# A change to a kernel

A Trainium2 kernel in Tile for eight cores. Each change is traced through the code before it is run; then its result is given, and at the end why.

## The inputs

From the reference program:

~~~python
D_MODEL = 1024
BATCH = 1
SEQ = 256
DEPTH = 2
D_RNN = D_MODEL
RG_HEADS = 4
RG_BLOCK = D_RNN // RG_HEADS
RG_CONV_WIDTH = 4
RG_C = 8.0
D_CONV = D_MODEL
CONV_KERNEL = 31
D_FF = D_MODEL * 7 // 2
N_EXPERTS = 8
TOP_K = 2
D_FF_EXPERT = D_MODEL * 7 // 2
RMS_EPS = 1e-6
LN_EPS = 1e-5
kernel_name = "hybrid_rglru_conformer_moe_trunk"
_drawn_inputs = setup_float32
def setup_float32(seed: int = 0) -> dict:
    key = jax.random.key(0)
    ks = jax.random.split(key, 32)
    f32 = jnp.float32
    n_even = (DEPTH + 1) // 2
    n_odd = DEPTH // 2
    def nrm(k, shape, fan_in):
        return jax.random.normal(k, shape, f32) * (fan_in ** -0.5)
    def small(k, shape, scale=0.02):
        return jax.random.normal(k, shape, f32) * scale
    u = jax.random.uniform(ks[11], (n_even, D_RNN), f32, minval=0.9, maxval=0.999)
    rec_lambda = jnp.log(u) - jnp.log1p(-u)
    return {
        "x": jax.random.normal(ks[0], (BATCH, SEQ, D_MODEL), f32),
        "norm_mix": 1.0 + small(ks[1], (DEPTH, D_MODEL)),
        "norm_ffn": 1.0 + small(ks[2], (DEPTH, D_MODEL)),
        "norm_out": 1.0 + small(ks[3], (D_MODEL,)),
        "rec_w_in": nrm(ks[4], (n_even, D_MODEL, 2 * D_RNN), D_MODEL),
        "rec_conv_w": nrm(ks[5], (n_even, RG_CONV_WIDTH, D_RNN), RG_CONV_WIDTH),
        "rec_conv_b": small(ks[6], (n_even, D_RNN)),
        "rec_gate_a_w": nrm(ks[7], (n_even, RG_HEADS, RG_BLOCK, RG_BLOCK), RG_BLOCK),
        "rec_gate_a_b": small(ks[8], (n_even, RG_HEADS, RG_BLOCK)),
        "rec_gate_x_w": nrm(ks[9], (n_even, RG_HEADS, RG_BLOCK, RG_BLOCK), RG_BLOCK),
        "rec_gate_x_b": small(ks[10], (n_even, RG_HEADS, RG_BLOCK)),
        "rec_lambda": rec_lambda,
        "rec_w_out": nrm(ks[12], (n_even, D_RNN, D_MODEL), D_RNN),
        "ffn_w_gate_up": nrm(ks[13], (n_even, D_MODEL, 2 * D_FF), D_MODEL),
        "ffn_w_down": nrm(ks[14], (n_even, D_FF, D_MODEL), D_FF),
        "cnv_w_pw1": nrm(ks[15], (n_odd, D_MODEL, 2 * D_CONV), D_MODEL),
        "cnv_b_pw1": small(ks[16], (n_odd, 2 * D_CONV)),
        "cnv_dw_w": nrm(ks[17], (n_odd, CONV_KERNEL, D_CONV), CONV_KERNEL),
        "cnv_dw_b": small(ks[18], (n_odd, D_CONV)),
        "cnv_ln_g": 1.0 + small(ks[19], (n_odd, D_CONV)),
        "cnv_ln_b": small(ks[20], (n_odd, D_CONV)),
        "cnv_w_pw2": nrm(ks[21], (n_odd, D_CONV, D_MODEL), D_CONV),
        "cnv_b_pw2": small(ks[22], (n_odd, D_MODEL)),
        "moe_router": nrm(ks[23], (n_odd, D_MODEL, N_EXPERTS), D_MODEL),
        "moe_w_gate_up": nrm(ks[24], (n_odd, N_EXPERTS, D_MODEL, 2 * D_FF_EXPERT), D_MODEL),
        "moe_w_down": nrm(ks[25], (n_odd, N_EXPERTS, D_FF_EXPERT, D_MODEL), D_FF_EXPERT),
    }
def setup_float32(seed=0):
    import zlib
    import numpy as np
    out = dict(_drawn_inputs(seed))
    spreads = {}
    factors = {'norm_out': 27.07,
     'rec_gate_a_b': 8.0,
     'rec_gate_x_b': 8.0,
     'cnv_ln_b': 2.967,
     'cnv_b_pw1': 3.46,
     'cnv_dw_b': 2.718,
     'cnv_ln_g': 2.818}
    for name, (base, spread) in spreads.items():
        noise = np.random.default_rng([zlib.crc32(name.encode()), seed]).standard_normal(out[name].shape)
        drawn = base * np.exp(spread * noise) if base else spread * noise
        out[name] = __import__('jax').numpy.asarray(drawn.astype(out[name].dtype))
    for name, factor in factors.items():
        out[name] = (out[name] * factor).astype(out[name].dtype)
    return out
def setup_inputs():
    return {k: jnp.asarray(v).astype(jnp.bfloat16) for k, v in setup_float32(0).items()}
~~~

## The kernel

This version passes the check below. Parts that the changes do not touch are left out, as marked.

~~~python
import concourse.bass as bass
import concourse.tile as tile
from concourse import mybir, masks
BF = mybir.dt.bfloat16
FH = mybir.dt.float16
F32 = mybir.dt.float32
U32 = mybir.dt.uint32
I32 = mybir.dt.int32
A = mybir.AluOpType
ACT = mybir.ActivationFunctionType
ET = mybir.EngineType
PSUM = bass.MemoryType.PSUM
EIGHT = ("core_a", "core_b", "hbm")
HEAD = ("core_a", "core_b")
GROUPS = [list(range(8))]
P = 128
T = 256
CAP = 128
CAPS = (64, 72, 80, 88, 96, 104, 112, 120, 128)
FE = 3584
RMS_EPS = 1e-6
LN_EPS = 1e-5
def input_shard_spec():
    return {
        "rec_gate_a_w": (None, HEAD, None, "hbm"),
# ... lines 26 to 37 left out
    }
def kernel(tc, ins, outs):
    with tc.manual_schedule(engines={ET.PE, ET.DVE, ET.Activation, ET.Pool, ET.SP}):
        body(tc, ins, outs)
def body(tc, ins, outs):
    nc = tc.nc
    out = outs[0]
    V, G, S, PE, SP = nc.vector, nc.gpsimd, nc.scalar, nc.tensor, nc.sync
    def exchange(dst, src, repeat=None, rearrange=None):
        with tc.collective(replica_groups=GROUPS, shared_outs=[dst], sems=1) as cc:
            (recv,) = cc.sems
            inc = cc.remote_dma_broadcast_einops(dst, src, remote_sem=recv, repeat=repeat, rearrange=rearrange)
            cc.wait_inc(recv, inc, acquire=[dst])
    def exchange_stats(dst, src, sdst, ssrc):
        with tc.collective(replica_groups=GROUPS, shared_outs=[dst, sdst], sems=2) as cc:
            r0, r1 = cc.sems
            i0 = cc.remote_dma_broadcast_einops(dst, src, remote_sem=r0, repeat="R p f -> S p R f")
            i1 = cc.remote_dma_broadcast_einops(sdst, ssrc(), remote_sem=r1, repeat="R p f -> S p R f")
            cc.wait_inc(r0, i0, acquire=[dst])
            cc.wait_inc(r1, i1, acquire=[sdst])
    def load(out, in_, after=None):
        d = SP.dma_start(out=out, in_=in_)
        if after is not None:
            tc.add_manual_dep(d.ins, after.ins.name, mybir.DependencyInfo(mybir.DependencyClass.Sync, mybir.DependencyReason.DATA), reason="pace")
        return d
    with (
        tc.tile_pool(name="persist", bufs=1) as pool,
        tc.tile_pool(name="work", bufs=1) as work,
        tc.tile_pool(name="region", bufs=1) as region,
        tc.tile_pool(name="psum", bufs=1, space=PSUM) as psum,
    ):
        def ps(tag, dt=F32, n=512):
            return psum.tile([P, n], dt, name="ps_" + tag, tag=tag)
        def at(offset, shape, dt, name):
            return region.tile(shape, dt, name=name, tag=name, offset=offset)
        def slot(tag, shape, dt, name):
            return work.tile(shape, dt, name=name, tag=tag)
        xs = slot("slot0", [P, 2, 1024], BF, "xs")
        for k in range(2):
            load(xs[:, k, :], ins["x"][0, k * P:(k + 1) * P, :])
# ... lines 78 to 81 left out
        S.dma_start(out=rown[:], in_=ins["norm_mix"].rearrange("l (k p) -> (l k) p", p=P))
        ident = work.tile([P, P], BF, name="ident")
# ... lines 84 to 111 left out
        rt = work.tile([P, 8], BF, name="rt")
# ... lines 113 to 123 left out
        def load_bulk(n, after=None):
            for _ in range(n):
                kind, b, h, q = bulk.pop(0)
                if kind == "g":
                    if gu[b] is None:
                        gu[b] = pool.tile([P, 8, 2, 512], BF, name="gu%d" % b) if b < 6 else at(0, [P, 8, 2, 512], BF, "gu6")
                    load(gu[b][:, 2 * q:2 * q + 2, h, :], gsrc[:, 2 * q:2 * q + 2, h, b * 512:b * 512 + 512], after)
                else:
                    if wd[b] is None:
                        wd[b] = at((24576, 32768, 40960, 49152, 57344, 65536, 16384)[b], [P, 4, 1024], BF, "wd%d" % b)
                    load(wd[b][:, q, :], dsrc[:, 4 * b + q, :], after)
                after = None
        load_bulk(2)
        onesb = work.tile([P, P], BF, name="onesb")
        V.memset(onesb[:], 1.0)
        onesf = work.tile([P, P], F32, name="onesf")
        V.memset(onesf[:], 1.0)
        pw = ps("f")
        for _ in range(11):
            PE.matmul(pw[:, 0:P], lhsT=onesb[:], rhs=onesb[:], start=True, stop=True)
        mhalf = work.tile([P, 2], F32, name="mhalf")
        V.memset(mhalf[:], -0.5)
        identh = work.tile([P, P], FH, name="identh")
        V.tensor_copy(identh[:], ident[:])
        identf = work.tile([P, P], F32, name="identf")
        V.tensor_copy(identf[:], ident[:])
        ident4 = at(24064, [P, P], BF, "ident4")
        V.tensor_scalar(ident4[:], ident[:], 4.0, None, A.mult)
        upper = work.tile([P, P], BF, name="upper")
        G.affine_select(out=upper[:], in_=onesb[:], pattern=[[1, P]], compare_op=A.is_gt, fill=0.0, base=0, channel_multiplier=-1)
        iota = work.tile([P, CAP], FH, name="iota")
        G.iota(iota[:], [[1, CAP]], base=0, channel_multiplier=0, allow_small_or_imprecise_dtypes=True)
        G.dma_start(out=rowb[2:33, :], in_=ins["cnv_dw_w"][0])
# ... lines 157 to 159 left out
        limits = work.tile([1, len(CAPS)], F32, name="limits")
        for i, c in enumerate(CAPS):
            V.memset(limits[:, i:i + 1], float(c))
        invh = work.tile([P, P], FH, name="invh")
        V.memset(invh[:], 1.0 / 1024)
        invb = work.tile([P, P], BF, name="invb")
        V.memset(invb[:], 1.0 / 1024)
        fill = work.tile([P, T], BF, name="fill")
        V.memset(fill[:], 0.5)
        def warm(n, src=None, tag="f"):
            pw = ps(tag)
            src = fill[:] if src is None else src
            for _ in range(n):
                PE.matmul(pw[:, 0:T], lhsT=onesb[:] if src.dtype == BF else identh[:], rhs=src, start=True, stop=True)
        def rstd(dst, src, n, eps):
            V.tensor_scalar(dst, src, 1.0 / n, eps, A.mult, A.add)
            np_, w = dst.shape
            G.tensor_tensor(dst, dst, mhalf[:np_, :w], A.pow)
        def spread_diag(r2):
            dd = slot("dd", [P, 2, P], F32, "dd")
            for t in range(2):
                V.tensor_scalar(dd[:, t, :], identf[:], r2[:, t:t + 1], None, A.mult)
            return dd
        def spread(r2, name, o=None, dd=None):
            if dd is None:
                dd = spread_diag(r2)
            pb = ps("m")
            for t in range(2):
                PE.matmul(pb[:, t * P:t * P + P], lhsT=onesf[:], rhs=dd[:, t, :], start=True, stop=True)
            if o is None:
                return pb
            rb = at(o, [P, T], F32, "rb" + name)
            S.copy(rb[:], pb[:, 0:T])
            return (pb, rb) if name == "b" else rb
        veca = work.tile([P, 29], F32, name="veca")
        pv = ps("y0", BF, 1024)
        ss = work.tile([P, 2], F32, name="ss")
        rs = work.tile([P, 2], F32, name="rs")
        col = work.tile([P, 12], F32, name="col")
        junk = slot("slot4", [P, 2, 1024], BF, "junk")
        for t in range(2):
            S.activation(junk[:, t, :], xs[:, t, :], ACT.Square, accum_out=ss[:, t:t + 1])
        xT = slot("slot3", [P, 8, T], FH, "xT")
        pxs = [ps("g", BF, 1024), ps("u", BF, 1024)]
        for t in range(2):
            for k in range(8):
                PE.transpose(pxs[k // 4][:, (k % 4) * T + t * P:(k % 4) * T + t * P + P], xs[:, t, k * P:k * P + P], ident[:])
            if t == 0:
                PE.transpose(pv[:, 0:16], rown[:], ident[:16, :16])
                V.tensor_copy(veca[:, 13:29], pv[:, 0:16])
                for _ in range(4):
                    PE.matmul(pw[:, 0:P], lhsT=onesb[:], rhs=onesb[:], start=True, stop=True)
        pv1 = ps("y1", BF, 1024)
        def gain(k):
            src = pxs[k // 4][:, (k % 4) * T:(k % 4) * T + T]
            if k >= 4:
                S.activation(xT[:, k, :], src, ACT.Copy, scale=veca[:, 13 + k:14 + k])
            else:
                V.tensor_scalar(xT[:, k, :], src, veca[:, 13 + k:14 + k], None, A.mult)
        for k in range(8):
            gain(k)
            if k == 1:
                rstd(rs[:], ss[:], 1024, RMS_EPS)
        px0, px1, py = ps("g2"), ps("u2"), ps("f")
        for k in (0, 4, 1, 5, 2, 6, 3, 7):
            if k == 1:
                PE.transpose(pv1[:, 0:13], rowa[:], ident[:13, :13])
            PE.matmul(px0[:, 0:T], lhsT=wx[:, k, 0:P], rhs=xT[:, k, :], start=(k == 0), stop=(k == 7))
            PE.matmul(px1[:, 0:T], lhsT=wx[:, k, P:T], rhs=xT[:, k, :], start=(k == 0), stop=(k == 7))
        V.tensor_copy(veca[:, 0:13], pv1[:, 0:13])
        V.scalar_tensor_tensor(col[:, 0:1], veca[:, 12:13], -1.0, veca[:, 12:13], A.mult, A.min)
        dgr = at(38912, [P, 8, P], BF, "dgr")
# ... lines 232 to 290 left out
        V.tensor_tensor(yh[:], hs[:], ge2[:], A.mult)
        S.activation(col[:, 7:8], col[:, 0:1], ACT.Silu)
        yg = slot("slot2", [P, 8, T], FH, "yg")
        exchange(yg[:], yh[:], repeat="R p f -> S p R f")
        vecb = work.tile([P, 68], F32, name="vecb")
        pv2 = ps("m", BF, 1024)
# ... lines 297 to 299 left out
        hg = work.tile([P, 1], F32, name="hg")
        V.tensor_scalar(hg[:], vecb[:, 1:2], 0.5, None, A.mult)
        dgc = at(49152, [P, 31, P], BF, "dgc")
        def taps(a, b):
            for j in range(a, b):
                m = V.tensor_scalar(dgc[:, j, :], ident[:], vecb[:, 2 + j:3 + j], 0.5, A.mult, A.mult)
            return m
        m_p1 = taps(0, 3)
        taps(3, 11)
        wh = work.tile([P, 8], F32, name="wh")
# ... lines 310 to 312 left out
        for t in range(2):
            PE.matmul(ph[:, t * P:t * P + P], lhsT=xo[:, t, :], rhs=ident4[:], start=(t == 0), stop=False)
        for k in range(8):
            m = PE.matmul(ph[:, 0:T], lhsT=wout[:, k, :], rhs=yg[:, k, :], start=False, stop=(k == 7))
            if k == 0:
                m_e1 = m
        h1b = at(65536 + 6720, [P, T], FH, "h1b")
        S.activation(h1b[:], ph[:, 0:T], ACT.Copy, scale=0.25)
        h1g = slot("slot0", [P, 8, T], FH, "h1g")
        sg1 = work.tile([P, 8, 2], F32, name="sg1")
        sg2 = work.tile([P, 8, 2], F32, name="sg2")
        pace = []
        def token_squares(src, name):
            def make():
                sq = at(66560 if name == "1" else 67584, [P, T], BF, "sq" + name)
                S.activation(sq[:], src, ACT.Square)
                pst = ps("y0")
                for t in range(2):
                    PE.matmul(pst[:, t:t + 1], lhsT=sq[:, t * P:t * P + P], rhs=onesb[:, 0:1], start=True, stop=True)
                st = work.tile([P, 2], F32, name="st" + name)
                pace.append(V.tensor_copy(st[:], pst[:, 0:2]))
                return st[:]
            return make
        exchange_stats(h1g[:], h1b[:], sg1[:], token_squares(h1b[:], "1"))
        pw1 = at(57344, [P, 2, 8, P], BF, "pw1")
        psrc = ins["cnv_w_pw1"][0].rearrange("(k p) n -> p k n", p=P)
        fdn = at(40960, [P, 4, 1024], BF, "fdn")
# ... lines 340 to 344 left out
        def token_rstd(sg, name):
            r2 = work.tile([P, 2], F32, name="r2" + name)
            V.tensor_reduce(r2[:], sg[:].rearrange("p r t -> p t r"), mybir.AxisListType.X, A.add)
            rstd(r2[:], r2[:], 1024, RMS_EPS)
            return r2
        hn = slot("slot3", [P, 8, T], FH, "hn")
        for k in range(8):
            V.tensor_scalar(hn[:, k, :], h1g[:, k, :], vecb[:, 34 + k:35 + k], None, A.mult)
        r1 = token_rstd(sg1, "a")
        load(fdn[:, 2, :], fdsrc[:, 2, :], after=pace[0])
        load(fdn[0:64, 3, :], ins["ffn_w_down"][0, 384:448, :])
        load(pw1[:, 1], psrc[:, :, bass.ds(pid * P + 1024, P)])
        load(pw1[:, 0], psrc[:, :, bass.ds(pid * P, P)])
        pw2 = at(0, [P, 8, P], BF, "pw2")
        load(pw2[:], ins["cnv_w_pw2"][0].rearrange("(k p) n -> p k n", p=P)[:, :, bass.ds(pid * P, P)])
        g4 = at(22528, [4, T], BF, "g4")
        load(g4[:], ins["norm_out"].rearrange("(j f) -> j f", j=4))
        load_bulk(10)
        pf = [ps("g"), ps("g2"), ps("u"), ps("u2")]
        for i in range(4):
            for k in range(8):
                if i < 3:
                    for h in range(2):
                        PE.matmul(pf[i][:, h * T:h * T + T], lhsT=fgu[:, k, h, i * P:i * P + P], rhs=hn[:, k, :],
                                  start=(k == 0 and h == 0), stop=(k == 7 and h == 1))
                else:
                    for h in range(2):
                        PE.matmul(pf[3][64 * h:64 * h + 64, 0:T], lhsT=fgu[:, k, h, 384:448], rhs=hn[:, k, :], start=(k == 0), stop=(k == 7))
            if i == 0:
                rb1 = spread(r1, "a", 65536)
        taps(19, 23)
        blk = work.tile([P, P], F32, name="blk")
        b32 = work.tile([P, 32], F32, name="b32")
        V.tensor_reduce(b32[:], identf[:].rearrange("p (i c) -> p c i", i=4), mybir.AxisListType.X, A.add)
        V.tensor_scalar(blk[:].rearrange("p (j c) -> p j c", j=4), b32[:].unsqueeze(1).to_broadcast([P, 4, 32]), 1.0 / 1024, None, A.mult)
        fold = work.tile([P, 48], FH, name="fold")
        V.memset(fold[:], 0.0)
        comb = work.tile([P, 136], FH, name="comb")
        V.memset(comb[:], 0.0)
        with nc.allow_low_precision("exact: zeros and ones"):
            V.tensor_reduce(fold[:, 16:32], identf[:].rearrange("p (r c) -> p c r", r=8), mybir.AxisListType.X, A.add)
        V.tensor_copy(comb[:, 0:128].rearrange("p (t e) -> p t e", e=8)[:, :, 7], fold[:, 16:32])
        actf = at(61440, [P, 4, T], FH, "actf")
        gs = slot("slot5", [P, 4, T], F32, "gs")
        us = slot("slot2", [P, 4, T], F32, "us")
        for i in range(4):
            m = P if i < 3 else 64
            V.tensor_tensor(gs[0:m, i, :], pf[i][0:m, 0:T], rb1[0:m, :], A.mult)
            S.activation(gs[0:m, i, :], gs[0:m, i, :], ACT.Silu)
            usl = pf[i][:, T:2 * T] if i < 3 else pf[3][64:P, 0:T]
            V.tensor_tensor(us[0:m, i, :], usl, rb1[P - m:P, :], A.mult)
            V.tensor_tensor(actf[0:m, i, :], us[0:m, i, :], gs[0:m, i, :], A.mult)
        part = slot("slot4", [P, 8, T], FH, "part")
        pd = [ps("y0"), ps("y1"), ps("g"), ps("g2"), ps("u")]
        fdv = fdn[:].rearrange("p i (m q) -> p i q m", q=8)
        def fdown(q, i):
            m = P if i < 3 else 64
            bk = q // 2 if q < 7 else 4
            w = 2 if bk < 3 else 1
            PE.matmul(pd[bk][:, (q % w) * T:(q % w) * T + T], lhsT=fdv[0:m, i, q], rhs=actf[0:m, i, :],
                      start=(i == 0 and q % w == 0), stop=(i == 3 and q % w == w - 1))
# ... lines 406 to 416 left out
        for bk in range(3):
            o = part[:, 2 * bk:2 * bk + 2, :].rearrange("p a b -> p (a b)")
            if bk == 1:
                V.tensor_copy(o, pd[bk][:])
            else:
                S.copy(o, pd[bk][:])
        V.tensor_copy(part[:, 6, :], pd[3][:, 0:T])
        m_p3 = S.copy(part[:, 7, :], pd[4][:, 0:T])
        prt = slot("slot1", [P, 8, T], FH, "prt")
        with tc.collective(replica_groups=GROUPS, shared_outs=[prt[:]], sems=4) as cc:
            incs = [sum(cc.remote_dma_broadcast_einops(prt[:, q, :], part[:, q, :], remote_sem=cc.sems[i], rearrange="R (S t) f -> S (R t) f")
                        for q in (2 * i, 2 * i + 1)) for i in range(4)]
            for i in range(4):
                cc.wait_inc(cc.sems[i], incs[i], acquire=[prt[:, 2 * i:2 * i + 2, :]])
        s4 = at(70208, [4, 4, 32], BF, "s4")
        V.tensor_copy(s4[:], ident[0:4, 0:4].unsqueeze(2).to_broadcast([4, 4, 32]))
        pgg = ps("y0")
        PE.matmul(pgg[:, 0:T], lhsT=s4[:].rearrange("p a b -> p (a b)"), rhs=g4[:], start=True, stop=True)
        gfo = work.tile([P, T], BF, name="gfo")
        S.copy(gfo[:], pgg[:, 0:T])
        ph2 = ps("m")
        PE.matmul(ph2[:, 0:T], lhsT=identh[:], rhs=h1b[:], start=True, stop=False)
        for q in range(8):
            if q == 6:
                warm(5, part[:, 7, :])
            PE.matmul(ph2[:, 0:T], lhsT=comb[:, 7 - q:135 - q], rhs=prt[:, q, :], start=False, stop=(q == 7))
        h2b = at(65536 + 7232, [P, T], FH, "h2b")
        V.tensor_copy(h2b[:], ph2[:, 0:T])
        h2g = slot("slot2", [P, 8, T], FH, "h2g")
        exchange_stats(h2g[:], h2b[:], sg2[:], token_squares(ph2[:, 0:T], "2"))
        load_bulk(1, after=m_p3)
        warm(13, h2b[:])
        hn2 = slot("slot3", [P, 8, T], FH, "hn2")
        for k in range(8):
            if k == 1:
                r2 = token_rstd(sg2, "b")
            if k in (2, 4, 6):
                S.activation(hn2[:, k, :], h2g[:, k, :], ACT.Copy, scale=veca[:, 21 + k:22 + k])
            else:
                V.tensor_scalar(hn2[:, k, :], h2g[:, k, :], veca[:, 21 + k:22 + k], None, A.mult)
        dd2 = spread_diag(r2)
        load_bulk(12, after=pace[1])
        pvg, pvv = ps("g"), ps("u")
        for k in range(8):
            PE.matmul(pvg[:, 0:T], lhsT=pw1[:, 1, k, :], rhs=hn2[:, k, :], start=(k == 0), stop=(k == 7))
        def pvv_part(ks):
            for k in ks:
                PE.matmul(pvv[:, 0:T], lhsT=pw1[:, 0, k, :], rhs=hn2[:, k, :], start=(k == 0), stop=(k == 7))
        pvs = at(65536, [P, T], F32, "pvs")
        S.copy(pvs[:], pvg[:, 0:T])
        pvv_part(range(0, 3))
        pb2, rb2 = spread(r2, "b", 66560 + 2048, dd2)
        pvv_part(range(3, 8))
        warm(8)
        tg = at(66560, [P, T], F32, "tg")
        V.tensor_tensor(tg[:], pvs[:], pb2[:, 0:T], A.mult)
        S.activation(tg[:], tg[:], ACT.Tanh, scale=0.5, bias=hg[:])
        tv = slot("slot1", [P, T], F32, "tv")
        V.tensor_tensor(tv[:], pvv[:, 0:T], rb2[:], A.mult)
        V.tensor_scalar(tv[:], tv[:], vecb[:, 0:1], None, A.add)
        up = at(65536 + 4096, [P, 30 + T], FH, "up")
        V.memset(up[:, 0:30], 0.0)
        V.scalar_tensor_tensor(up[:, 30:], tg[:], 1.0, tv[:], A.add, A.mult)
        pcv = ps("y0")
        for j in range(23):
            PE.matmul(pcv[:, 0:T], lhsT=dgc[:, j, :], rhs=up[:, j:j + T], start=(j == 0), stop=False)
        cacc = [at(65536 + 2048 * (1 - i), [P, T], FH, "cacc%d" % i) for i in range(2)]
        for i in range(8):
            tap, acc = up[:, 23 + i:23 + i + T], cacc[i % 2][:]
            if i < 2:
                V.tensor_scalar(acc, tap, wh[:, i:i + 1], None, A.mult)
            else:
                V.scalar_tensor_tensor(acc, tap, wh[:, i:i + 1], acc, A.mult, A.add)
        for i in range(2):
            PE.matmul(pcv[:, 0:T], lhsT=identh[:], rhs=cacc[i][:], start=False, stop=(i == 1))
        uc = at(65024, [P, T], FH, "uc")
        m_uc = S.activation(uc[:], pcv[:, 0:T], ACT.Identity, bias=vecb[:, 33:34])
        ut = work.tile([P, 8, 32], FH, name="ut")
        exchange(ut[:], uc[:].rearrange("p (s t) -> p s t", s=8), rearrange="R p S f -> S p R f")
        load_bulk(5, after=m_uc)
        rtg = work.tile([P, 8], FH, name="rtg")
        V.tensor_scalar(rtg[:], rt[:], vecb[:, 67:68], None, A.mult)
        pidf = work.tile([P, 1], F32, name="pidf")
        V.tensor_copy(pidf[:], iota[:, bass.ds(pid, 1)])
        S.activation(col[:, 8:9], col[:, 11:12], ACT.Sqrt)
        warm(7, uc[:])
        pl, pq = ps("g"), ps("u")
# ... lines 504 to 508 left out
        S.activation(usq[:], un[:], ACT.Square)
        ug = slot("slot1", [P, 8, 32], F32, "ug")
        V.tensor_tensor(ug[:], un[:], vecb[:, 50:58].unsqueeze(2).to_broadcast([P, 8, 32]), A.mult)
        warm(8)
# ... lines 513 to 515 left out
        vr = work.tile([P, 2, 32], F32, name="vr")
        V.tensor_scalar(vr[:, 0, :], pq[:, 0:32], 1.0, LN_EPS, A.mult, A.add)
        S.activation(vr[:, 0, :], vr[:, 0, :], ACT.Sqrt)
        S.activation(col[:, 9:10], col[:, 0:1], ACT.Silu)
        V.reciprocal(vr[:, 1, :], vr[:, 0, :])
        V.tensor_tensor(ug[:], ug[:], vr[:, 1, :].unsqueeze(1).to_broadcast([P, 8, 32]), A.mult)
        V.tensor_tensor(ug[:], ug[:], vecb[:, 58:66].unsqueeze(2).to_broadcast([P, 8, 32]), A.add)
        sl = work.tile([P, 8, 32], FH, name="sl")
        m_sl = S.activation(sl[:], ug[:], ACT.Silu)
        slg = slot("slot5", [P, 8, T], FH, "slg")
        slf = sl[:].rearrange("p k t -> p (k t)")
        exchange(slg[:], slf, repeat="R p f -> S p R f")
        load_bulk(3, after=m_sl)
        ph3 = [ps("g2"), ps("u2")]
        hx = h2b[:].rearrange("p (s x t) -> p x s t", s=8, x=2)
        for x in range(2):
            PE.matmul(ph3[x][:, 0:P], lhsT=identh[:], rhs=hx[:, x], start=True, stop=False)
        warm(14, slf)
        slx = slg[:].rearrange("p r (k t) -> p r k t", k=8)
        h3c = work.tile([P, 2, P], FH, name="h3c")
        h3s = work.tile([P, 2, P], BF, name="h3s")
        for x in range(2):
            for k in range(8):
                PE.matmul(ph3[x][:, 0:P], lhsT=pw2[:, k, :], rhs=slx[:, :, k, 16 * x:16 * x + 16], start=False, stop=(k == 7))
        bias = vecb[:, 66:67]
        V.tensor_scalar(h3c[:, 0, :], ph3[0][:, 0:P], bias, None, A.add)
        S.activation(h3s[:, 0, :], h3c[:, 0, :], ACT.Square)
        V.tensor_scalar(h3c[:, 1, :], ph3[1][:, 0:P], bias, None, A.add)
        V.tensor_tensor(h3s[:, 1, :], h3c[:, 1, :], h3c[:, 1, :], A.mult)
        plg, ptr = ps("g"), ps("u", FH, 1024)
# ... lines 546 to 549 left out
        st9 = work.tile([P, 2, 9], F32, name="st9")
        V.tensor_copy(st9[:], plg[:, 0:32].rearrange("p (x c) -> p x c", x=2)[:, :, 0:9])
        h3r = work.tile([P, T], FH, name="h3r")
        m_p7 = S.copy(h3r[:], ptr[:, 0:T])
        ha = slot("slot0", [P, 8, 2, P], FH, "ha")
        haf = ha[:].rearrange("p r x c -> p r (x c)")
        sg9 = work.tile([P, 8, 18], F32, name="sg9")
        with tc.collective(replica_groups=GROUPS, shared_outs=[haf, sg9[:]], sems=2) as cc:
            rg, rh = cc.sems
            ginc = cc.remote_dma_broadcast_einops(sg9[:], st9[:].rearrange("p x c -> p (x c)"), remote_sem=rg, repeat="R p f -> S p R f")
            inc = cc.remote_dma_broadcast_einops(haf, h3r[:], remote_sem=rh, repeat="R p f -> S p R f")
            cc.wait_inc(rg, ginc, acquire=[sg9[:]])
            cc.wait_inc(rh, inc, acquire=[haf])
        load_bulk(len(bulk), after=m_p7)
        ownm = work.tile([P, 1], F32, name="ownm")
        V.tensor_reduce(ownm[:], identf[:, bass.ds(pid * 16, 16)], mybir.AxisListType.X, A.add)
        osel = work.tile([P, 2, 32], FH, name="osel")
        for x in range(2):
            V.tensor_scalar(osel[:, x, :], fold[:, 16 - 16 * x:48 - 16 * x], ownm[:], None, A.mult)
        warm(18, h3r[:])
        lg = work.tile([P, 2, 9], F32, name="lg")
        V.tensor_reduce(lg[:].rearrange("p x c -> p (x c)"), sg9[:].rearrange("p r c -> p c r"), mybir.AxisListType.X, A.add)
        r3 = work.tile([P, 2], F32, name="r3")
        rstd(r3[:], lg[:, :, 8], 1024, RMS_EPS)
        m8 = work.tile([P, 2, 8], F32, name="m8")
        i8 = work.tile([P, 2, 8], U32, name="i8")
# ... lines 576 to 579 left out
        eq = work.tile([P, 2, 2], F32, name="eq")
        V.tensor_copy(eq[:], i8[:, :, 0:2])
        V.tensor_scalar(eq[:], eq[:], pidf[:], None, A.is_equal)
        mk = work.tile([P, 2], BF, name="mk")
        V.tensor_tensor(mk[:], eq[:, :, 0], eq[:, :, 1], A.add)
        mr = work.tile([P, 2], F32, name="mr")
        V.tensor_tensor(mr[:], mk[:], r3[:], A.mult)
        df = work.tile([P, 2], F32, name="df")
        V.tensor_tensor(df[:], m8[:, :, 0], m8[:, :, 1], A.subtract)
        V.tensor_tensor(df[:], df[:], r3[:], A.mult)
        S.activation(df[:], df[:], ACT.Tanh, scale=0.5)
        pp = ps("m")
        PE.matmul(pp[:, 0:2], lhsT=upper[:], rhs=mk[:], start=True, stop=False)
        PE.matmul(pp[:, 1:2], lhsT=onesb[:], rhs=mk[:, 0:1], start=False, stop=False)
        for x in range(2):
            PE.matmul(pp[:, 2:3], lhsT=onesb[:], rhs=mk[:, x:x + 1], start=False, stop=(x == 1))
        warm(6)
        pos = work.tile([P, 3], F32, name="pos")
        V.tensor_copy(pos[:], pp[:, 0:3])
        hT = slot("slot3", [P, 8, CAP], FH, "hT")
        sel = work.tile([P, 2, CAP], FH, name="sel")
        selg = work.tile([P, 2, CAP], FH, name="selg")
        def select(dst, scale):
            for x in range(2):
                V.tensor_scalar(dst[:, x, :], iota[:], pos[:, x:x + 1], scale[:, x:x + 1], A.is_equal, A.mult)
        def gather():
            for h in range(2):
                for i in range(2):
                    c = 4 * h + 2 * i
                    pgt = ps((("g", "u"), ("f", "m"))[i][h])
                    for kk in range(2):
                        for x in range(2):
                            PE.matmul(pgt[:, kk * CAP:kk * CAP + CAP], lhsT=ha[:, c + kk, x, :], rhs=sel[:, x, :], start=(x == 0), stop=(x == 1))
                    if c:
                        V.tensor_tensor(hT[:, c:c + 2, :], pgt[:, 0:2 * CAP].rearrange("p (a b) -> p a b", a=2),
                                        vecb[:, 42 + c:44 + c].unsqueeze(2).to_broadcast([P, 2, CAP]), A.mult)
                    else:
                        for kk in range(2):
                            S.activation(hT[:, kk, :], pgt[:, kk * CAP:kk * CAP + CAP], ACT.Copy, scale=vecb[:, 42 + kk:43 + kk])
        select(sel, mr)
        over = work.tile([1, len(CAPS)], F32, name="over")
        V.tensor_scalar(over[:], limits[:], pos[0:1, 2:3], None, A.is_lt)
        arm = work.tile([1, 1], I32, name="arm")
        with nc.allow_low_precision("small integer"):
            V.tensor_reduce(arm[:], over[:], mybir.AxisListType.X, A.add)
        gather()
        gm = work.tile([P, 2], F32, name="gm")
        gd = work.tile([P, 2], F32, name="gd")
        V.tensor_tensor(gd[:], eq[:, :, 0], eq[:, :, 1], A.subtract)
        V.tensor_tensor(gd[:], gd[:], df[:], A.mult)
        V.tensor_tensor(gd[:], gd[:], mk[:], A.add)
        V.tensor_scalar(gm[:], gd[:], 0.5, None, A.mult)
        select(selg, gm)
        sgT = work.tile([P, 2, 2, P], FH, name="sgT")
        sgs = slot("slot5", [P, 2, 512], F32, "sgs")
        ye = slot("slot2", [P, 2, 1024], FH, "ye")
        yo = slot("slot4", [P, 2, 1024], FH, "yo")
        am = [work.tile([P, 512], FH, name="am%d" % i) for i in range(2)]
        def act(b, n, o):
            pgb = ps("g2" if b % 2 == 0 else "g")
            pub = ps("u2" if b % 2 == 0 else "u")
            for h, dst in ((0, pgb), (1, pub)):
                for i in range(4):
                    for k in range(8):
                        PE.matmul(dst[:, i * n:i * n + n], lhsT=gu[b][:, k, h, i * P:i * P + P], rhs=hT[:, k, 0:n], start=(k == 0), stop=(k == 7))
            yield
            S.activation(sgs[:, b % 2, 0:4 * n], pgb[:, 0:4 * n], ACT.Silu)
            V.tensor_tensor(am[b % 2][:, 0:4 * n], sgs[:, b % 2, 0:4 * n], pub[:, 0:4 * n], A.mult)
            yield
        def down(yp, b, n, order):
            for i, h in order:
                PE.matmul(yp[h][:], lhsT=am[b % 2][:, i * n:i * n + CAP], rhs=wd[b][:, i, h * 512:h * 512 + 512],
                          start=(b == 0 and i == 0), stop=(b == 6 and i == 3))
        def down_t(yt, b, n):
            for i in range(4):
                for c in range(8):
                    PE.matmul(yt[c // 4][:, (c % 4) * CAP:(c % 4) * CAP + n], lhsT=wd[b][:, i, c * P:c * P + P],
                              rhs=am[b % 2][:, i * (CAP if b == 1 else n):i * (CAP if b == 1 else n) + n],
                              start=(b == 1 and i == 0 and c % 4 == 0), stop=(b == 5 and i == 3 and c % 4 == 3))
        both = [(i, h) for i in range(4) for h in range(2)]
        def head(yp, o):
            V.memset(yo[:, 0, :], 0.0)
            a = act(0, CAP, o)
            next(a)
            psg = ps("f", FH, 1024)
            for x in range(2):
                PE.transpose(psg[:, x * P:x * P + P], selg[:, x, :], identh[:])
            next(a)
            a = act(1, CAP, o)
            next(a)
            down(yp, 0, CAP, both)
            V.tensor_copy(sgT[:, o, :, :], psg[:, 0:2 * P].rearrange("p (a b) -> p a b", a=2))
            next(a)
        def rest(yp, n, last, o):
            yt = [ps("f"), ps("m")]
            yts = yo[:, 0, :].rearrange("p (c n) -> p c n", c=8)
            for b in range(2, 7):
                a = act(b, n, o)
                next(a)
                if b == 6:
                    next(a)
                down_t(yt, b - 1, n)
                if b < 6:
                    next(a)
            for h, e in ((0, S.copy), (1, V.tensor_copy)):
                e(yts[:, 4 * h:4 * h + 4, 0:n], yt[h][:].rearrange("p (c n) -> p c n", c=4)[:, :, 0:n])
            def turn(h):
                for c in range(4):
                    PE.matmul(yp[h][:, c * P:c * P + P], lhsT=yts[:, 4 * h + c, :], rhs=identh[:], start=False, stop=False)
            down(yp, 6, n, [(0, 0), (1, 0), (2, 0), (0, 1), (1, 1)])
            turn(0)
            down(yp, 6, n, [(3, 0), (2, 1)])
            turn(1)
            down(yp, 6, n, [(3, 1)])
            S.copy(ye[0:n, o, 0:512], yp[0][0:n, :])
            V.tensor_copy(ye[0:n, o, 512:1024], yp[1][0:n, :])
            if last:
                scatter(n, o, 0)
                for x in range(2):
                    for j in range(4):
                        PE.matmul(yp[0][32 * j:32 * j + 32, 0:T], lhsT=osel[:, x, :], rhs=ha[:, 2 * j:2 * j + 2, x, :], start=(x == 0), stop=False)
                scatter(n, o, 1)
        def scatter(n, o, h):
            for x in range(2):
                po = ps(("g", "g2", "u", "u2")[2 * x + h])
                for i in range(o + 1):
                    m = P if i < o else n
                    PE.matmul(po[:], lhsT=sgT[0:m, i, x, :], rhs=ye[0:m, i, h * 512:h * 512 + 512], start=(i == 0), stop=(i == o))
                if x:
                    V.tensor_copy(yo[:, x, h * 512:h * 512 + 512], po[:])
                else:
                    S.copy(yo[:, x, h * 512:h * 512 + 512], po[:])
        dispatch = {e: nc.values_load(arm[0:1, 0:1], engines=[e], min_val=0, max_val=len(CAPS)) for e in (ET.PE, ET.DVE, ET.Activation)}
        hint = tc.switch_hint(dispatch, len(CAPS) + 1, "expert")
        yp = [ps("y0"), ps("y1")]
        head(yp, 0)
        for case in tc.Switch(dispatch, len(CAPS) + 1, hint):
            if case < len(CAPS):
                rest(yp, CAPS[case], True, 0)
            else:
                rest(yp, CAP, False, 0)
                V.tensor_scalar(pos[:], pos[:], -float(CAP), None, A.add)
                select(sel, mr)
                gather()
                select(selg, gm)
                head(yp, 1)
                rest(yp, CAP, True, 1)
        yr = slot("slot1", [P, 2, 1024], FH, "yr")
        with tc.collective(replica_groups=GROUPS, shared_outs=[yr[:]], sems=1) as cc:
            (recv,) = cc.sems
            inc = sum(cc.remote_dma_broadcast_einops(yr[:, x, 512 * h:512 * h + 512], yo[:, x, 512 * h:512 * h + 512], remote_sem=recv,
                                                     rearrange="R (S t) f -> S (R t) f") for h in range(2) for x in range(2))
            cc.wait_inc(recv, inc, acquire=[yr[:]])
        pf3 = yp[0]
        for x in range(2):
            for j in range(4):
                PE.matmul(pf3[32 * j:32 * j + 32, 0:T], lhsT=fold[:, 16 - 16 * x:48 - 16 * x], rhs=yr[:, x, j * T:j * T + T], start=False, stop=(x == 1))
        s3 = work.tile([P, 1], F32, name="s3")
        jk = slot("dd", [P, T], F32, "jk")
        S.activation(jk[:], pf3[:, 0:T], ACT.Square, accum_out=s3[:])
        pr = ps("m")
        PE.matmul(pr[:, 0:1], lhsT=blk[:], rhs=s3[:], start=True, stop=True)
        r4 = work.tile([P, 1], F32, name="r4")
        rstd(r4[:], pr[:, 0:1], 1.0, RMS_EPS)
        of = work.tile([P, T], BF, name="of")
        V.scalar_tensor_tensor(of[:], pf3[:, 0:T], r4[:], gfo[:], A.mult, A.mult)
        oa = slot("slot2", [P, 8, T], BF, "oa")
        with tc.collective(replica_groups=GROUPS, shared_outs=[oa[:]], sems=2) as cc:
            incs = [cc.remote_dma_broadcast_einops(oa[64 * i:64 * i + 64], of[64 * i:64 * i + 64, :], remote_sem=cc.sems[i], repeat="R p f -> S p R f")
                    for i in range(2)]
            for i in range(2):
                cc.wait_inc(cc.sems[i], incs[i], acquire=[oa[64 * i:64 * i + 64]])
        for j in range(4):
            (nc.sync, nc.scalar)[j % 2].dma_start(
                out=out[0].rearrange("(r t) n -> t r n", r=8)[:, :, j * T:j * T + T], in_=oa[32 * j:32 * j + 32, :, :])
~~~

## The check

Each version is built for the chip and then run in the instruction-level simulator with its race detector on. The run must end, and the outputs must be finite and agree with the reference within bounds. A version can fail by a data race, a semaphore race, a deadlock, NaN or inf, wrong values, a read of memory that it has not written, or a refusal by the build. The simulator fills memory that was never written with NaN and refuses most reads of bytes that still belong to an earlier tile. Tile gives a tile its slot at its first write; tiles of one tag take their slots in the order in which the code first writes them, while other ready work may be reordered; a deadlock over slots is found when the kernel is built. The race detector takes semaphore waits and drains, with what follows from them, as order. Queue order serves between TensorE's matmuls and transposes, except in the row-tile case below; on another engine it does not order a compute instruction's write after an earlier compute instruction's read, whatever the distance. It also counts as data races, when nothing orders them, two engines on one PSUM bank and 32-partition quadrant, reads included; two matmuls from different row tiles of one tiling mode into one bank and quadrant; and two Pool instructions in which different Q7 cores both read or both write the same 16 partitions, the cores being counted from each operand's start partition. A wait on an engine's compute instruction covers its earlier compute instructions. Most reads of SBUF or PSUM bytes last written under another tensor's name are refused, padding included.

## Change 1, to the kernel above

~~~diff
--- before.py
+++ after.py
@@ -141,6 +141,8 @@
         pw = ps("f")
         for _ in range(11):
             PE.matmul(pw[:, 0:P], lhsT=onesb[:], rhs=onesb[:], start=True, stop=True)
+        epsc = work.tile([P, 1], F32, name="epsc")
+        V.memset(epsc[:], RMS_EPS)
         mhalf = work.tile([P, 2], F32, name="mhalf")
         V.memset(mhalf[:], -0.5)
         identh = work.tile([P, P], FH, name="identh")
@@ -373,6 +375,9 @@
             if i == 0:
                 rb1 = spread(r1, "a", 65536)
         taps(19, 23)
+        pw1g = at(32768, [P, 2, 8, P], FH, "pw1g")
+        for k in range(8):
+            V.tensor_scalar(pw1g[:, :, k, :], pw1[:, :, k, :], veca[:, 21 + k:22 + k], None, A.mult)
         blk = work.tile([P, P], F32, name="blk")
         b32 = work.tile([P, 32], F32, name="b32")
         V.tensor_reduce(b32[:], identf[:].rearrange("p (i c) -> p c i", i=4), mybir.AxisListType.X, A.add)
@@ -446,27 +451,20 @@
         exchange_stats(h2g[:], h2b[:], sg2[:], token_squares(ph2[:, 0:T], "2"))
         load_bulk(1, after=m_p3)
         warm(13, h2b[:])
-        hn2 = slot("slot3", [P, 8, T], FH, "hn2")
-        for k in range(8):
-            if k == 1:
-                r2 = token_rstd(sg2, "b")
-            if k in (2, 4, 6):
-                S.activation(hn2[:, k, :], h2g[:, k, :], ACT.Copy, scale=veca[:, 21 + k:22 + k])
-            else:
-                V.tensor_scalar(hn2[:, k, :], h2g[:, k, :], veca[:, 21 + k:22 + k], None, A.mult)
+        r2 = token_rstd(sg2, "b")
         dd2 = spread_diag(r2)
         load_bulk(12, after=pace[1])
         pvg, pvv = ps("g"), ps("u")
         for k in range(8):
-            PE.matmul(pvg[:, 0:T], lhsT=pw1[:, 1, k, :], rhs=hn2[:, k, :], start=(k == 0), stop=(k == 7))
+            PE.matmul(pvg[:, 0:T], lhsT=pw1g[:, 1, k, :], rhs=h2g[:, k, :], start=(k == 0), stop=(k == 7))
         def pvv_part(ks):
             for k in ks:
-                PE.matmul(pvv[:, 0:T], lhsT=pw1[:, 0, k, :], rhs=hn2[:, k, :], start=(k == 0), stop=(k == 7))
+                PE.matmul(pvv[:, 0:T], lhsT=pw1g[:, 0, k, :], rhs=h2g[:, k, :], start=(k == 0), stop=(k == 7))
         pvs = at(65536, [P, T], F32, "pvs")
         S.copy(pvs[:], pvg[:, 0:T])
-        pvv_part(range(0, 3))
+        pvv_part(range(0, 5))
         pb2, rb2 = spread(r2, "b", 66560 + 2048, dd2)
-        pvv_part(range(3, 8))
+        pvv_part(range(5, 8))
         warm(8)
         tg = at(66560, [P, T], F32, "tg")
         V.tensor_tensor(tg[:], pvs[:], pb2[:, 0:T], A.mult)
@@ -671,7 +669,6 @@
             V.tensor_copy(sgT[:, o, :, :], psg[:, 0:2 * P].rearrange("p (a b) -> p a b", a=2))
             next(a)
         def rest(yp, n, last, o):
-            yt = [ps("f"), ps("m")]
             yts = yo[:, 0, :].rearrange("p (c n) -> p c n", c=8)
             for b in range(2, 7):
                 a = act(b, n, o)
@@ -686,19 +683,19 @@
             def turn(h):
                 for c in range(4):
                     PE.matmul(yp[h][:, c * P:c * P + P], lhsT=yts[:, 4 * h + c, :], rhs=identh[:], start=False, stop=False)
-            down(yp, 6, n, [(0, 0), (1, 0), (2, 0), (0, 1), (1, 1)])
+            down(yp, 6, n, [(0, 0), (0, 1), (1, 0), (1, 1)])
             turn(0)
-            down(yp, 6, n, [(3, 0), (2, 1)])
             turn(1)
-            down(yp, 6, n, [(3, 1)])
+            down(yp, 6, n, [(2, 0), (3, 0), (2, 1), (3, 1)])
             S.copy(ye[0:n, o, 0:512], yp[0][0:n, :])
             V.tensor_copy(ye[0:n, o, 512:1024], yp[1][0:n, :])
             if last:
-                scatter(n, o, 0)
                 for x in range(2):
                     for j in range(4):
-                        PE.matmul(yp[0][32 * j:32 * j + 32, 0:T], lhsT=osel[:, x, :], rhs=ha[:, 2 * j:2 * j + 2, x, :], start=(x == 0), stop=False)
+                        PE.matmul(yt[0][32 * j:32 * j + 32, 0:T], lhsT=osel[:, x, :], rhs=ha[:, 2 * j:2 * j + 2, x, :], start=(x == 0), stop=False)
+                scatter(n, o, 0)
                 scatter(n, o, 1)
+                S.activation(col[:, 8:9], col[:, 11:12], ACT.Sqrt)
         def scatter(n, o, h):
             for x in range(2):
                 po = ps(("g", "g2", "u", "u2")[2 * x + h])
@@ -713,6 +710,7 @@
         hint = tc.switch_hint(dispatch, len(CAPS) + 1, "expert")
         yp = [ps("y0"), ps("y1")]
         head(yp, 0)
+        yt = [ps("f"), ps("m")]
         for case in tc.Switch(dispatch, len(CAPS) + 1, hint):
             if case < len(CAPS):
                 rest(yp, CAPS[case], True, 0)
@@ -730,25 +728,26 @@
             inc = sum(cc.remote_dma_broadcast_einops(yr[:, x, 512 * h:512 * h + 512], yo[:, x, 512 * h:512 * h + 512], remote_sem=recv,
                                                      rearrange="R (S t) f -> S (R t) f") for h in range(2) for x in range(2))
             cc.wait_inc(recv, inc, acquire=[yr[:]])
-        pf3 = yp[0]
+        pf3 = yt[0]
         for x in range(2):
             for j in range(4):
                 PE.matmul(pf3[32 * j:32 * j + 32, 0:T], lhsT=fold[:, 16 - 16 * x:48 - 16 * x], rhs=yr[:, x, j * T:j * T + T], start=False, stop=(x == 1))
         s3 = work.tile([P, 1], F32, name="s3")
         jk = slot("dd", [P, T], F32, "jk")
         S.activation(jk[:], pf3[:, 0:T], ACT.Square, accum_out=s3[:])
-        pr = ps("m")
+        pr = ps("y1")
         PE.matmul(pr[:, 0:1], lhsT=blk[:], rhs=s3[:], start=True, stop=True)
         r4 = work.tile([P, 1], F32, name="r4")
-        rstd(r4[:], pr[:, 0:1], 1.0, RMS_EPS)
+        S.activation(s3[:], pr[:, 0:1], ACT.Sqrt, bias=epsc[:])
+        V.reciprocal(r4[:], s3[:])
         of = work.tile([P, T], BF, name="of")
         V.scalar_tensor_tensor(of[:], pf3[:, 0:T], r4[:], gfo[:], A.mult, A.mult)
         oa = slot("slot2", [P, 8, T], BF, "oa")
-        with tc.collective(replica_groups=GROUPS, shared_outs=[oa[:]], sems=2) as cc:
-            incs = [cc.remote_dma_broadcast_einops(oa[64 * i:64 * i + 64], of[64 * i:64 * i + 64, :], remote_sem=cc.sems[i], repeat="R p f -> S p R f")
-                    for i in range(2)]
-            for i in range(2):
-                cc.wait_inc(cc.sems[i], incs[i], acquire=[oa[64 * i:64 * i + 64]])
+        with tc.collective(replica_groups=GROUPS, shared_outs=[oa[:]], sems=4) as cc:
+            incs = [cc.remote_dma_broadcast_einops(oa[32 * i:32 * i + 32], of[32 * i:32 * i + 32, :], remote_sem=cc.sems[i], repeat="R p f -> S p R f")
+                    for i in range(4)]
+            for i in range(4):
+                cc.wait_inc(cc.sems[i], incs[i], acquire=[oa[32 * i:32 * i + 32]])
         for j in range(4):
             (nc.sync, nc.scalar)[j % 2].dma_start(
                 out=out[0].rearrange("(r t) n -> t r n", r=8)[:, :, j * T:j * T + T], in_=oa[32 * j:32 * j + 32, :, :])
~~~

### Trace

1. The diff, hunk by hunk:
   - a. `epsc`: a new work tile [P,1] F32, set to RMS_EPS by VectorE.
   - b. `pw1g` at region 32768, [P,2,8,P] FH, 4096 bytes per partition (32768 to 36864). Eight VectorE multiplies read `pw1` and `veca[:, 21 + k]`.
   - c. `hn2` (slot3) goes. The `pvg` and `pvv` matmuls read `pw1g` and `h2g`, and `pvv` splits at 5 instead of 3.
   - d. `rest` no longer makes `yt`. The order of `down` and `turn` changes, the `osel` matmuls target `yt[0]`, and a Sqrt activation into `col[:, 8:9]` is added.
   - e. `yt = [ps("f"), ps("m")]` is made once, after `head(yp, 0)` and before the Switch.
   - f. `pf3 = yt[0]`, and `pr` moves from tag "m" to "y1".
   - g. `rstd` at the end becomes a Sqrt activation with bias `epsc`, then `V.reciprocal`.
   - h. The last exchange goes from two 64-partition pieces to four of 32, with sems=4.

2. `epsc`: is it written before it is read, and legal as a bias? `V.memset(epsc[:], RMS_EPS)` stands near the top and covers all 128 partitions. The only reader is `S.activation(s3[:], pr[:, 0:1], ACT.Sqrt, bias=epsc[:])`, a per-partition [P,1] bias, which the Trainium skill's ScalarE page allows. Growth is one small padded tile. Closed.

3. `pw1g` values: `hn2[p,k,t]` was `h2g[p,k,t] * veca[p,21+k]`, contracted over p and k with `pw1[p,h,k,:]`. The new form puts the factor on `pw1` at the same p and k. For k=0 it is column 21, for k=4 column 25, for k=7 column 28, the last of 29. `pw1g` and `h2g` are both FH. The sums are the same products, and fp16 keeps more mantissa than the bf16 source. Values close.

4. `pw1g` space: which tiles share 32768 to 36864? `wd[1]` occupies 32768 to 40960. `dgr` starts at 38912, so it does not meet it. The placement of `fgu` and the order of `bulk` are in left-out lines. Could a `wd[1]` load clobber `pw1g`? Tile orders a later tile's first write behind the release of the tile whose bytes it takes, and that release depends on every `pw1g` matmul. If `load_bulk(12, after=pace[1])` reaches `wd[1]`, SP waits for `pvv_part(range(5, 8))`. Those matmuls need `pw1g`, written from `pw1`, whose loads precede that call on SP, and `h2g` from the collective. No printed SP load after that call feeds them, so no cycle shows. The rest depends on unseen lines.

5. `pvv` split: the flags are `start=(k == 0)` and `stop=(k == 7)`. Ranges 0..4 and 5..7 cover each k once, and `spread` writes tag "m" while `pvv` holds "u". A clear in another bank leaves the sum alone. `h2g` in slot2 is now read by these matmuls. The next printed slot2 user is `ye`, far later. Closed.

6. `down` for b=6: the calls list (0,0),(0,1),(1,0),(1,1), then (2,0),(3,0),(2,1),(3,1). All eight pairs appear once, and `stop` falls on i=3 for each h, after both turns. Start came from b=0. Closed.

7. `yt` across the Switch. Its tags have one slot each (`tile_pool(name="psum", bufs=1, space=PSUM)`).
   - Before the Switch, `gather()` uses `ps((("g", "u"), ("f", "m"))[i][h])`: for i=1, "f" at h=0 and "m" at h=1. Then `head` uses `psg = ps("f")`, which is copied to `sgT`. All of these finish before `yt` is written.
   - First write of `yt`: `down_t(yt, 1, n)` in the first `rest`, at b=2. From there `yt[0]` holds slot "f" and `yt[1]` slot "m".
   - Cases 0 to 8 call `rest(yp, CAPS[case], True, 0)`, and none of them makes another "f" or "m" tile.

8. Does a case allocate "f" or "m" while `yt` is live? The last case runs `rest(yp, CAP, False, 0)`, then `select(sel, mr)`, `gather()`, `select(selg, gm)`, `head(yp, 1)`, `rest(yp, CAP, True, 1)`. In that `gather`, h=0 i=1 makes a new tile of tag "f" (c=2) and writes it by matmul; h=1 i=1 does so for "m" (c=6). `head(yp, 1)` then makes another "f" for `psg`. In the old code each `rest` made its own `yt`, so the first pair was released after the two `yts` copies and `gather` could take the slots.

9. When is the new `yt[0]` released? The release depends on all its accessors. These include the second `rest` (`down_t(yt, 1, n)` with o=1, the `yts` copy, the `osel` matmuls), then `pf3 = yt[0]` with the `fold` matmuls, the Square and the final `scalar_tensor_tensor`. For `yt[1]`, the second `rest` writes and reads it again. So the "f" write in `gather` needs the release of `yt[0]`. That release needs PE matmuls coming later in the same case, and those need `hT` from this very `gather`. For "m" likewise, `yt[1]` is released only after the second `rest`, which needs `hT[:, 6:8]` from the "m" tile. Each waits on the other.

10. Could a data-dependent case never be taken and so be harmless? `for case in tc.Switch(...)` traces every case at build, so the overflow body is scheduled whatever `arm` holds. With one slot per tag there is no spare slot. The cycle is not closed by any line.

11. Remaining places. The `osel` matmuls write `yt[0]` columns 0:256 with start at x=0, after the `yts` copies of the same tile, a dependency Tile tracks. The scatters use "g","g2","u","u2", so the partial sum is undisturbed. `pr` in "y1" follows the `ye` copy of `yp[1]`. `S.activation(s3...)` overwrites `s3` after its matmul read, a tracked dependency. Four exchanges cover partitions 0..127 in steps of 32, each waited on its own semaphore with `acquire`, matching the four output loads. `col[:, 11:12]` is already read by a Sqrt earlier. No further fault shows.

12. Weighing: the region sharing of `pw1g` shows no failure in the printed lines. The `yt` hoist is certain on every schedule: the overflow case asks for "f" and "m" while `yt` holds both until later work that depends on that request. It is met at build, before any value is computed, so the forecast is a deadlock over PSUM slots.

Verdict before the run: it deadlocks (chance of passing: 4 in 100).

### Result

The version deadlocked.

~~~text
concourse.bass_interp.DeadlockException: Deadlock detected!
Tile ps_f_6773 (needed by I-6774, InstMatmult from kernel.py::610) is waiting for a slot of tag 'f' of pool 'psum' (bufs=1); all of that tag's slots are held by ps_f_1371.
If the tiles on a line above must be live at the same time, raise bufs= for their tag or give some of them another tag.
Core 0, ins I-6775, InstMatmult from kernel.py::610 deadlocked waiting for instruction I-6774, InstMatmult from kernel.py::610 to start in instruction I-6775
Core 0, ins I-6776, InstMatmult from kernel.py::610 deadlocked waiting for instruction I-6775, InstMatmult from kernel.py::610 to start in instruction I-6776
Core 0, ins I-6778, InstTensorTensor from kernel.py::612 deadlocked waiting for instruction I-6775, InstMatmult from kernel.py::610 to complete in instruction I-6778
Core 0, ins I-6778, InstTensorTensor from kernel.py::612 deadlocked waiting for instruction I-6777, InstMatmult from kernel.py::610 to complete in instruction I-6778
Core 0, ins I-6783, InstMatmult from kernel.py::610 deadlocked waiting for instruction I-6781, InstMatmult from 
~~~

## Trying a fix

Step 9 found it: I-6774 is the overflow `gather()` matmul wanting `ps_f_6773`, while `ps_f_1371`, the hoisted `yt[0]`, holds tag 'f' (bufs=1). "m" and `psg` repeat it. With all eight banks claimed, `gather()` and `head` must borrow `yt`; `psg` then takes an fp32-output identity matmul.

~~~diff
--- before.py
+++ after.py
@@ -601,9 +601,10 @@
             for x in range(2):
                 V.tensor_scalar(dst[:, x, :], iota[:], pos[:, x:x + 1], scale[:, x:x + 1], A.is_equal, A.mult)
+        yt = [ps("f"), ps("m")]
         def gather():
             for h in range(2):
                 for i in range(2):
                     c = 4 * h + 2 * i
-                    pgt = ps((("g", "u"), ("f", "m"))[i][h])
+                    pgt = yt[h] if i else ps(("g", "u")[h])
                     for kk in range(2):
                         for x in range(2):
@@ -660,7 +661,7 @@
             a = act(0, CAP, o)
             next(a)
-            psg = ps("f", FH, 1024)
+            psg = yt[0]
             for x in range(2):
-                PE.transpose(psg[:, x * P:x * P + P], selg[:, x, :], identh[:])
+                PE.matmul(psg[:, x * P:x * P + P], lhsT=selg[:, x, :], rhs=identh[:], start=True, stop=True)
             next(a)
             a = act(1, CAP, o)
@@ -711,5 +712,4 @@
         yp = [ps("y0"), ps("y1")]
         head(yp, 0)
-        yt = [ps("f"), ps("m")]
         for case in tc.Switch(dispatch, len(CAPS) + 1, hint):
             if case < len(CAPS):
~~~

No new "f" or "m" tile is asked for after the first `gather()`, so both slot cycles vanish; reuse inside `yt` is ordered by tracked accesses. The identity matmul copies `selg` exactly, and `down_t` restarts each bank after the `sgT` copy. The residual sum starts only after the last `yts` copy. Risks are a fault hidden behind the deadlock, in the `pw1g` region, the new Sqrt ending or the four-piece exchange; none shows in the printed lines. Chance of passing: 83 in 100.

The patched version passed the check.

The run confirms the patch for the check, not on a chip. It cures the slot cycle and keeps change 1 except the place where `yt` is made, which moves before `gather()`; no single hunk was tested alone. It gives up the transpose into `psg` for a matmul. The eight tags do fill the eight banks, but "must borrow `yt`" is false: of their tiles only `yp` and `yt` have to stay live across the overflow `gather()`. "g", "u", "g2" and "u2" come free, so other tags would also do.

## Why change 1 failed

A tile of a one-slot tag keeps its slot from its first write to its last use, and the message states the slot rule; the lifetime comes from the code. The hoist stretched that lifetime over the overflow case's own requests.

Before the change each `rest` made its own `yt`, free once copied to `yts`, and the final sum was kept in `yp[0]`, whose tag no arm asks for again.

On a chip. The build stops while the instructions are being ordered, so no program exists and nothing reaches a chip.

The trace in hindsight. The forecast was right, and by the true cause. Steps 7 to 9 decided it, and step 10 rightly held that every case is traced at build. Step 11 calls the four output stores loads. Step 8 also foresaw the request in `head(yp, 1)`, and step 9 the one for "m"; the patched version removes both. Step 4 rested on left-out lines (`fgu`, the `bulk` order) and was left open; the patched version keeps `pw1g` and passes, which settles that doubt for the check. The pass likewise agrees with steps 5, 6 and 11 in the simulator, though it tests none of them alone.

To carry over. When a PSUM tile of a one-slot tag is hoisted out of a function so that it outlives a Switch, list every later request for that tag in every arm, rarely taken ones included. Any request whose first write falls between the tile's first write and its last use, and which that last use must follow, by data or by an engine's queue order, is a deadlock at build.
